# Interleaved decode attention: PSUM tile assignment in the prompt heads, KV page prefetch, and the queue for the convolution state load

A Trainium2 kernel in Tile, reviewed for correctness before it was run.

## The reference

~~~python
import jax, jax.numpy as jnp
from jax import lax
import numpy as np
D_MODEL = 2048
BATCH = 1
SEQ = 512
DEPTH = 1
DEC_BATCH = 8
DEC_SEQ = 8
PAST_LEN = 2048
PAGE_SIZE = 128
N_HEADS = 8
HEAD_DIM = 128
ATT_WIDTH = N_HEADS * HEAD_DIM
CONV_WIDTH = D_MODEL - ATT_WIDTH
CONV_K = 31
D_FF = 4 * D_MODEL
PLE_DIM = 256
Q_BLOCK = 128
EPS = 1e-6
IN_WIDTH = 3 * ATT_WIDTH + N_HEADS + 2 * CONV_WIDTH
FORGET_BIAS_MIN = 3.0
FORGET_BIAS_MAX = 10.0
kernel_name = 'fox_conformer_hybrid_step'
def rms_norm(x, g):
    xf = x.astype(jnp.float32)
    y = xf * lax.rsqrt(jnp.mean(xf * xf, axis=-1, keepdims=True) + EPS)
    return (y * g.astype(jnp.float32)).astype(x.dtype)
def layer_norm(x, g, b):
    xf = x.astype(jnp.float32)
    mu = jnp.mean(xf, axis=-1, keepdims=True)
    xc = xf - mu
    y = xc * lax.rsqrt(jnp.mean(xc * xc, axis=-1, keepdims=True) + EPS)
    return (y * g.astype(jnp.float32) + b.astype(jnp.float32)).astype(x.dtype)
def mixer_inputs(x, g_mix, w_in, b_f):
    h = rms_norm(x, g_mix) @ w_in
    B, L = x.shape[0], x.shape[1]
    q, k, v, f_logit, c_in = jnp.split(
        h, [ATT_WIDTH, 2 * ATT_WIDTH, 3 * ATT_WIDTH, 3 * ATT_WIDTH + N_HEADS], axis=-1)
    q = q.reshape(B, L, N_HEADS, HEAD_DIM)
    k = k.reshape(B, L, N_HEADS, HEAD_DIM)
    v = v.reshape(B, L, N_HEADS, HEAD_DIM)
    logf = jax.nn.log_sigmoid((f_logit + b_f).astype(jnp.float32))
    u = c_in[..., :CONV_WIDTH] * jax.nn.sigmoid(c_in[..., CONV_WIDTH:])
    return q, k, v, logf, u
def fox_attention_prompt(q, k, v, logf):
    B, L = q.shape[0], q.shape[1]
    scale = HEAD_DIM ** -0.5
    c = jnp.cumsum(logf, axis=1).transpose(0, 2, 1)
    kpos = jnp.arange(L)
    def block(i):
        start = i * Q_BLOCK
        qs = lax.dynamic_slice_in_dim(q, start, Q_BLOCK, axis=1)
        cq = lax.dynamic_slice_in_dim(c, start, Q_BLOCK, axis=2)
        s = jnp.einsum('bqhd,bkhd->bhqk', qs, k).astype(jnp.float32) * scale
        s = s + cq[..., :, None] - c[..., None, :]
        qpos = start + jnp.arange(Q_BLOCK)
        s = jnp.where(kpos[None, :] <= qpos[:, None], s, -jnp.inf)
        p = jax.nn.softmax(s, axis=-1).astype(v.dtype)
        return jnp.einsum('bhqk,bkhd->bqhd', p, v)
    out = lax.map(block, jnp.arange(L // Q_BLOCK))
    return out.transpose(1, 0, 2, 3, 4).reshape(B, L, N_HEADS, HEAD_DIM)
def fox_attention_sample(q, k_new, v_new, logf_new, k_past, v_past, logf_past):
    T = q.shape[1]
    P = k_past.shape[1]
    scale = HEAD_DIM ** -0.5
    lp = logf_past.astype(jnp.float32)
    r_past = (lax.cumsum(lp, axis=1, reverse=True) - lp).transpose(0, 2, 1)
    cn = jnp.cumsum(logf_new, axis=1).transpose(0, 2, 1)
    s_past = jnp.einsum('bqhd,bkhd->bhqk', q, k_past).astype(jnp.float32) * scale
    s_past = s_past + cn[..., :, None] + r_past[..., None, :]
    s_new = jnp.einsum('bqhd,bkhd->bhqk', q, k_new).astype(jnp.float32) * scale
    s_new = s_new + cn[..., :, None] - cn[..., None, :]
    causal = jnp.arange(T)[None, :] <= jnp.arange(T)[:, None]
    s_new = jnp.where(causal, s_new, -jnp.inf)
    p = jax.nn.softmax(jnp.concatenate([s_past, s_new], axis=-1), axis=-1).astype(v_new.dtype)
    return (jnp.einsum('bhqk,bkhd->bqhd', p[..., :P], v_past)
            + jnp.einsum('bhqk,bkhd->bqhd', p[..., P:], v_new))
def conv_heads(u_ext, conv_w, conv_b, ln_g, ln_b):
    y = lax.conv_general_dilated(
        u_ext, conv_w[:, None, :], window_strides=(1,), padding='VALID',
        dimension_numbers=('NWC', 'WIO', 'NWC'), feature_group_count=CONV_WIDTH)
    y = layer_norm(y + conv_b, ln_g, ln_b)
    return jax.nn.silu(y)
def finish_layer(x, attn, conv_y, pe, g_attn_out, w_out, g_mlp, w_up, w_down, g_ple, w_ple, w_ple_gate):
    B, L = x.shape[0], x.shape[1]
    attn = rms_norm(attn, g_attn_out.reshape(N_HEADS, HEAD_DIM)).reshape(B, L, ATT_WIDTH)
    x = x + jnp.concatenate([attn, conv_y], axis=-1) @ w_out
    hid = jnp.square(jax.nn.relu(rms_norm(x, g_mlp) @ w_up))
    x = x + hid @ w_down
    gate = jax.nn.sigmoid(rms_norm(x, g_ple) @ w_ple_gate)
    return x + (pe @ w_ple) * gate
def setup_inputs(seed: int = 0) -> dict:
    key = jax.random.key(seed)
    ks = jax.random.split(key, 32)
    n_pages = PAST_LEN // PAGE_SIZE
    n_used = DEC_BATCH * n_pages
    n_phys = (5 * n_used + 3) // 4
    f32 = jnp.float32
    nrm = lambda k, shape, s: (jax.random.normal(k, shape, f32) * s).astype(f32)
    perm = jax.random.permutation(ks[0], n_phys)[:n_used]
    page_table = perm.reshape(DEC_BATCH, n_pages).astype(jnp.int32)
    bias_base = jnp.linspace(FORGET_BIAS_MIN, FORGET_BIAS_MAX, N_HEADS, dtype=f32)
    cache_logf = jax.nn.log_sigmoid(
        bias_base + 0.5 * jax.random.normal(ks[5], (DEPTH, n_phys, PAGE_SIZE, N_HEADS), f32))
    return {
        'x_prompt': nrm(ks[1], (BATCH, SEQ, D_MODEL), 1.0),
        'x_sample': nrm(ks[2], (DEC_BATCH, DEC_SEQ, D_MODEL), 1.0),
        'cache_k': nrm(ks[3], (DEPTH, n_phys, PAGE_SIZE, N_HEADS, HEAD_DIM), 1.0),
        'cache_v': nrm(ks[4], (DEPTH, n_phys, PAGE_SIZE, N_HEADS, HEAD_DIM), 1.0),
        'cache_logf': cache_logf.astype(f32),
        'state_conv': nrm(ks[6], (DEPTH, DEC_BATCH, CONV_K - 1, CONV_WIDTH), 0.5),
        'page_table': page_table,
        'p_prompt': nrm(ks[7], (DEPTH, BATCH, SEQ, PLE_DIM), 1.0),
        'p_sample': nrm(ks[8], (DEPTH, DEC_BATCH, DEC_SEQ, PLE_DIM), 1.0),
        'w_in': nrm(ks[9], (DEPTH, D_MODEL, IN_WIDTH), D_MODEL ** -0.5),
        'b_f': bias_base[None, :] + nrm(ks[10], (DEPTH, N_HEADS), 0.2),
        'conv_w': nrm(ks[11], (DEPTH, CONV_K, CONV_WIDTH), CONV_K ** -0.5),
        'conv_b': nrm(ks[12], (DEPTH, CONV_WIDTH), 0.01),
        'conv_ln_g': 1.0 + nrm(ks[13], (DEPTH, CONV_WIDTH), 0.1),
        'conv_ln_b': nrm(ks[14], (DEPTH, CONV_WIDTH), 0.01),
        'g_attn_out': 1.0 + nrm(ks[15], (DEPTH, ATT_WIDTH), 0.1),
        'w_out': nrm(ks[16], (DEPTH, D_MODEL, D_MODEL), D_MODEL ** -0.5),
        'g_mix': 1.0 + nrm(ks[17], (DEPTH, D_MODEL), 0.1),
        'g_mlp': 1.0 + nrm(ks[18], (DEPTH, D_MODEL), 0.1),
        'w_up': nrm(ks[19], (DEPTH, D_MODEL, D_FF), D_MODEL ** -0.5),
        'w_down': nrm(ks[20], (DEPTH, D_FF, D_MODEL), D_FF ** -0.5),
        'g_ple': 1.0 + nrm(ks[21], (DEPTH, D_MODEL), 0.1),
        'w_ple': nrm(ks[22], (DEPTH, PLE_DIM, D_MODEL), PLE_DIM ** -0.5),
        'w_ple_gate': nrm(ks[23], (DEPTH, D_MODEL, D_MODEL), D_MODEL ** -0.5),
        'g_final': 1.0 + nrm(ks[24], (D_MODEL,), 0.1),
    }
def reference(x_prompt, x_sample, cache_k, cache_v, cache_logf, state_conv, page_table,
              p_prompt, p_sample, w_in, b_f, conv_w, conv_b, conv_ln_g, conv_ln_b,
              g_attn_out, w_out, g_mix, g_mlp, w_up, w_down, g_ple, w_ple, w_ple_gate, g_final):
    dec_b, n_pages = page_table.shape
    page = cache_k.shape[2]
    past = n_pages * page
    xp, xs = x_prompt, x_sample
    kp, vp, lfp, cvp = [], [], [], []
    ksm, vsm, lfs, cvs = [], [], [], []
    for l in range(DEPTH):
        post = (g_attn_out[l], w_out[l], g_mlp[l], w_up[l], w_down[l], g_ple[l], w_ple[l], w_ple_gate[l])
        q, k, v, logf, u = mixer_inputs(xp, g_mix[l], w_in[l], b_f[l])
        attn = fox_attention_prompt(q, k, v, logf)
        u_ext = jnp.concatenate([jnp.zeros((u.shape[0], CONV_K - 1, CONV_WIDTH), u.dtype), u], axis=1)
        cy = conv_heads(u_ext, conv_w[l], conv_b[l], conv_ln_g[l], conv_ln_b[l])
        xp = finish_layer(xp, attn, cy, p_prompt[l], *post)
        kp.append(k); vp.append(v); lfp.append(logf); cvp.append(u_ext[:, -(CONV_K - 1):])
        q, k, v, logf, u = mixer_inputs(xs, g_mix[l], w_in[l], b_f[l])
        k_past = cache_k[l][page_table].reshape(dec_b, past, N_HEADS, HEAD_DIM)
        v_past = cache_v[l][page_table].reshape(dec_b, past, N_HEADS, HEAD_DIM)
        lf_past = cache_logf[l][page_table].reshape(dec_b, past, N_HEADS)
        attn = fox_attention_sample(q, k, v, logf, k_past, v_past, lf_past)
        u_ext = jnp.concatenate([state_conv[l].astype(u.dtype), u], axis=1)
        cy = conv_heads(u_ext, conv_w[l], conv_b[l], conv_ln_g[l], conv_ln_b[l])
        xs = finish_layer(xs, attn, cy, p_sample[l], *post)
        ksm.append(k); vsm.append(v); lfs.append(logf); cvs.append(u_ext[:, -(CONV_K - 1):])
    y_prompt = rms_norm(xp, g_final)
    y_sample = rms_norm(xs, g_final)
    return (y_prompt, y_sample,
            jnp.stack(kp), jnp.stack(vp), jnp.stack(lfp), jnp.stack(cvp),
            jnp.stack(ksm), jnp.stack(vsm), jnp.stack(lfs), jnp.stack(cvs))
_drawn_inputs = setup_inputs
def setup_inputs(seed=0):
    import zlib
    import numpy as np
    out = dict(_drawn_inputs(seed))
    spreads = {}
    factors = {'conv_b': 8.0, 'conv_ln_b': 8.0, 'g_ple': 4.895}
    for name, (base, spread) in spreads.items():
        noise = np.random.default_rng([zlib.crc32(name.encode()), seed]).standard_normal(out[name].shape)
        drawn = base * np.exp(spread * noise) if base else spread * noise
        out[name] = __import__('jax').numpy.asarray(drawn.astype(out[name].dtype))
    for name, factor in factors.items():
        out[name] = (out[name] * factor).astype(out[name].dtype)
    return out
~~~

## The kernel before

This version deadlocked:

~~~text
DeadlockException: Deadlock detected!
Tile cvt_4801 (needed by I-4803, InstTensorScalarPtr from kernel.py::672) is waiting for a slot of tag 'cvt' (without tag= or offset=, a tile's tag is its name) of pool 'sm' (bufs=1); all of that tag's slots are held by cvt_4797.
Tile us_8800 (needed by I-8802, InstDMACopy from kernel.py::652) is waiting for a slot of tag 'us' (without tag= or offset=, a tile's tag is its name) of pool 'hd' (bufs=2); all of that tag's slots are held by us_4651, us_6248.
Tile O_3364 (needed by I-3365, InstMatmult from kernel.py::505) is waiting for a slot of tag 'O' (without tag= or offset=, a tile's tag is its name) of pool 'po' (bufs=1); all of that tag's slots are held by O_3230.
Tile pT_3434 (needed by I-3435, InstActivation from kernel.py::501) is waiting for a slot of tag 'pT' (without tag= or offset=, a tile's tag is its name) of pool 'hd' (bufs=1); all of that tag's slots are held by pT_3287.
Tile T_3465 (needed by I-3466, InstMatmult from kernel.py::577) is waiting for a slot of tag 'T' (without tag= or offset=, a tile's tag is its name) of pool 'pt' (bufs=1); all of that tag's slots are held by T_3431.
Tile kv_3443 (needed by I-3446, InstDMACopy from kernel.py::541) is waiting for a slot of tag 'kv' (without tag= or offset=, a tile's tag is its name) of pool 'dec' (bufs=5); all of that tag's slots are held by kv_3214, kv_3221, kv_3305, kv_3312, kv_3436.
[cut]
~~~

Parts that the change does not touch are left out, as marked.

~~~python
from collections import deque
from contextlib import ExitStack, nullcontext
import numpy as np
import concourse.bass as bass
import concourse.tile as tile
from concourse import mybir
F32 = mybir.dt.float32
F32R = mybir.dt.float32r
I32 = mybir.dt.int32
AF = mybir.ActivationFunctionType
ALU = mybir.AluOpType
AX = mybir.AxisListType
PSUM = bass.MemoryType.PSUM
DRAM = bass.MemoryType.DRAM
NR = 576
NPR = 512
HR = 288
KT = 16
NH = 8
NB = 8
NPG = 16
EPS = 1e-6
SCALE = 128.0 ** -0.5
NEG = -1.0e30
DOWN_FIRST = (2, 2, 2, 3, 3, 4, 4, 5)
OUT_ORDER = (0, 1, 4, 5, 6, 7, 2, 3)
C_ID, C_NMASK, C_KEEP = 0, 128, 640
C_TRIU, C_SLOW, C_MASK = 640, 768, 896
C_SEL16 = 1024
C_SELU = 1032
C_M16 = C_SELU + 512
C_M128 = C_M16 + 2
C_TRIS = C_M128 + 2
C_BM = C_TRIS + 32
C_T2 = C_BM + 8
C_END = C_T2 + 64
def const_pack():
# ... lines 38 to 58 left out
    for r in range(64):
# ... lines 60 to 62 left out
        for k in range(64):
            c[r, C_T2 + k] = (r % 8) <= (k % 8)
    return c
def f(ap):
    return ap.bitcast(F32)
class Shift:
    def __init__(self, t, off):
        self.t, self.off = t, off
    def __getitem__(self, i):
        p, c = i
        return self.t[p, c.start - self.off:c.stop - self.off]
class WStream:
    AHEAD = 2
# ... lines 76 to 78 left out
    def dma(self, i):
        if i < len(self.srcs) and i not in self.raw:
            t = self.pool.tile([128, 8, 128], F32, name="wraw", tag="wraw", bufs=3)
            self.nc.scalar.dma_start(t, self.srcs[i])
            self.raw[i] = t
    def prep(self, c):
        if c >= 2 * len(self.srcs) or c in self.hl:
            return
        self.dma(c // 2)
        src = self.raw[c // 2][:, 4 * (c % 2):4 * (c % 2) + 4, :]
        hi = self.pool.tile([128, 4, 128], F32R, name="whi", tag="whi", bufs=3)
        lo = self.pool.tile([128, 4, 128], F32R, name="wlo", tag="wlo", bufs=3)
# ... lines 91 to 94 left out
    def get(self):
# ... lines 96 to 98 left out
        self.at += 1
        return self.hl[c]
class Kern:
    def __init__(self, tc, a):
# ... lines 103 to 107 left out
    def rsqrt(self, pool, out, ms, shape, tag, t=None):
        nc = self.nc
        if t is None:
            t = pool.tile(shape, F32, name=f"rq{tag}", tag=f"rq{tag}")
# ... lines 112 to 124 left out
    def build(self):
        tc, nc, a = self.tc, self.nc, self.a
        with ExitStack() as top:
            dram = top.enter_context(tc.tile_pool(name="dram", bufs=1, space=DRAM))
            self.am = [dram.tile([128, 2, NR], F32, name=f"am{j}") for j in range(8)]
            self.ypre = [dram.tile([128, NR], F32, name=f"ypre{j}") for j in range(8)]
            self.pl = [dram.tile([128, 2, NR], F32, name=f"pl{j}") for j in range(8)]
            self.x1 = [dram.tile([128, 2, NR], F32, name=f"x1_{j}") for j in range(8)]
            self.x2 = [dram.tile([128, 2, NR], F32, name=f"x2_{j}") for j in range(8)]
            self.x3 = [dram.tile([128, 2, NR], F32, name=f"x3_{j}") for j in range(8)]
            self.up_in = [dram.tile([128, 7, HR], F32, name=f"ui{j}") for j in range(8)]
            self.gate_in = [dram.tile([128, 7, HR], F32, name=f"gi{j}") for j in range(8)]
            self.down_in = [dram.tile([128, 7, HR], F32, name=f"di{j}") for j in range(32)]
            cst = top.enter_context(tc.tile_pool(name="cst", bufs=1))
            self.ones = cst.tile([128, 128], F32, name="ones")
            nc.gpsimd.memset(self.ones, 1.0)
            self.es2 = top.enter_context(ExitStack())
            self.vecs = cst.tile([128, 4, KT], F32, name="vecs")
# ... lines 143 to 149 left out
    def phase1(self):
        tc, nc, a = self.tc, self.nc, self.a
        with ExitStack() as es:
            P = lambda name, bufs, **k: es.enter_context(tc.tile_pool(name=name, bufs=bufs, **k))
# ... lines 154 to 162 left out
            S_ = lambda: ps_.tile([128, 512], F32, name="S", tag="S")
            T_ = lambda: pt_.tile([128, 512], F32, name="T", tag="T")
            O_ = lambda: po_.tile([128, 512], F32, name="O", tag="O")
            U_ = lambda: pu.tile([128, 2, 512], F32, name="U", tag="U")
            self.S_, self.T_, self.O_, self.U_ = S_, T_, O_, U_
            xs = ExitStack()
            xp = xs.enter_context(tc.tile_pool(name="xp", bufs=1, side="right"))
            self.xh = [xp.tile([128, 2, NR], F32R, name=f"xh{j}") for j in range(8)]
            self.xl = [xp.tile([128, 2, NR], F32R, name=f"xl{j}") for j in range(8)]
            ck = c1.tile([128, C_KEEP], F32, name="ck")
# ... lines 173 to 175 left out
            pti = c1.tile([1, 128], I32, name="pti")
            nc.scalar.dma_start(pti, a["page_table"].rearrange("b p -> (b p)")[None, :])
            self.pti = pti
            bfb = c1.tile([128, 8], F32, name="bfb")
            nc.scalar.dma_start(bfb, a["b_f"].broadcast_to([128, 8]))
            cv = c1.tile([128, 8, 34], F32, name="cv")
            nc.scalar.dma_start(cv, a["convp"])
            self.cv = cv
            gat = c1.tile([128, 8], F32, name="gat")
# ... lines 185 to 189 left out
            xqp = xq.enter_context(tc.tile_pool(name="xq", bufs=1))
            for h in range(8):
                order.append(("h", h))
                order += {0: [("c", 0)], 4: [("c", 1)], 5: [("c", 2)], 7: [("c", c) for c in range(3, 8)]}.get(h, [])
            tiles = []
            for kind, i in order:
                tiles += [i, 8 + i, 16 + i] if kind == "h" else [24 + i, 32 + i]
            srcs = [a["w_ple"][q] for q in range(4)] + [a["w_main"][t][:, j:j + 8, :] for t in tiles for j in (0, 8)]
            self.ws = WStream(nc, w1, srcs)
            acc = hd.tile([128, NR], F32, name="xacc", tag="q", bufs=2)
            acc2 = hd.tile([128, NR], F32, name="xacc2", tag="q", bufs=2)
            ple = self.ple(xqp)
            next(ple)
            for j in range(8):
                raw = xqp.tile([128, 2, NR], F32, name="xraw", tag="xraw", bufs=2)
                nc.sync.dma_start(raw, a["x"][:, 2 * j:2 * j + 2, :])
                for i in range(2):
                    g = self.g_mix[:, 2 * j + i:2 * j + i + 1]
# ... lines 208 to 211 left out
                sq = xqp.tile([128, 2, NR], F32, name="xsq", tag="xsq", bufs=1)
                nc.scalar.activation(sq, raw, AF.Square)
                if j == 0:
                    nc.gpsimd.tensor_copy(acc, sq[:, 0, :])
                    nc.vector.tensor_copy(acc2, sq[:, 1, :])
                else:
                    nc.gpsimd.tensor_tensor(acc, acc, sq[:, 0, :], ALU.add)
                    nc.vector.tensor_tensor(acc2, acc2, sq[:, 1, :], ALU.add)
            for _ in ple:
                pass
            rb = c1.tile([128, NR], F32, name="rb")
            nc.vector.tensor_tensor(acc, acc, acc2, ALU.add)
            yt = xqp.tile([128, 2, NR], F32, name="xyt", tag="xsq", bufs=1)
            self.bcast_rstd(S_, yt[:, 0, :], yt[:, 1, :], acc, rb, 2048.0)
            xq.close()
            stp = st.enter_context(tc.tile_pool(name="stp", bufs=1, reuse_waits="tile"))
            self.stp = stp
            cs = stp.tile([128, C_END - C_KEEP], F32, name="cs")
# ... lines 230 to 232 left out
            identR = c1.tile([128, 128], F32R, name="identR")
            nc.vector.tensor_copy(identR, self.ident)
            maskR = c1.tile([128, 128], F32R, name="maskR")
            nc.vector.tensor_copy(maskR, col(C_MASK))
            sel16R = c1.tile([16, 8], F32R, name="sel16R")
            nc.vector.tensor_copy(sel16R, cp[:16, C_SEL16:C_SEL16 + 8])
            selUR = c1.tile([128, 4, 128], F32R, name="selUR")
# ... lines 240 to 242 left out
            self.q_s = c1.tile([128, 8, 88], F32, name="q_s")
            nc.gpsimd.memset(self.q_s[:, :, 64:], 0.0)
            self.k_s = c1.tile([128, 8, 64], F32, name="k_s")
            self.v_s = c1.tile([64, 8, 128], F32, name="v_s")
            self.att_s = c1.tile([128, 8, 64], F32, name="att_s")
            self.ysum = c1.tile([128, NR], F32, name="ysum")
            self.PTs = []
            for i in range(2):
                t = c1.tile([128, 152], F32, name=f"PTs{i}")
                nc.gpsimd.memset(t[:, 128:], 0.0)
                self.PTs.append(t)
            self.PTn = c1.tile([64, 56], F32, name="PTn")
            nc.gpsimd.memset(self.PTn[:, 32:], 0.0)
# ... lines 256 to 259 left out
            def tick():
# ... lines 261 to 267 left out
                if self.dec_gen is not None:
                    credit[0] += self.dec_rate
                    while credit[0] >= 1.0 and (done[0] < 15 * 8 or hb["h"] == 7):
                        credit[0] -= 1.0
                        done[0] += 1
# ... lines 273 to 278 left out
            for kind, i in order:
                if kind == "h":
# ... lines 281 to 286 left out
                    hb["h"] = i
                    side.append((self.prompt_head(i, dict(hb)), 2))
                    if i == 3:
                        while side and len(side) > 1:
                            tick()
                        st.close()
                        self.dec = es.enter_context(tc.tile_pool(name="dec", bufs=1, reuse_waits="tile"))
                        self.dec_gen = self.decode()
                        self.dec_rate = 2.1
                else:
                    for j in range(2):
                        run(self.gemm_tile(lambda u, j=j, ct=i: self.evac_cin(u, j, ct, hb)))
                    side.append((self.conv_tile(i, hb["ue"], hb["us"]), 1))
            xs.close()
            self.open2()
            print("units done", done[0] / 15)
            while side:
                tick()
            print("units done", done[0] / 15)
            live = [self.conv_norm(), self.dec_gen]
            while live:
                for g in list(live):
                    try:
# ... lines 310 to 312 left out
            for j in range(4):
                nc.sync.dma_start(self.am[j][:, :, NPR:], self.att_s[:, 2 * j:2 * j + 2, :])
    def mm6(self, u, wh, wl, xh, xl, first, last):
        for n, (w, x) in enumerate(((wh, xh), (wh, xl), (wl, xh))):
# ... lines 317 to 330 left out
    def f_proj(self, bfb):
        nc, a, c1, sm, cp = self.nc, self.a, self.c1, self.stp, self.cp
        wf = sm.tile([128, KT, 8], F32, name="wf")
        nc.scalar.dma_start(wf, a["w_f"])
        wfr = sm.tile([128, KT, 16], F32R, name="wfr")
# ... lines 336 to 345 left out
        fT = sm.tile([16, NR], F32, name="fT")
# ... lines 347 to 349 left out
        for rt in range(5):
            m = 128 if rt < 4 else 64
            nc.tensor.transpose(t[:m, rt * 16:rt * 16 + 16], fT[:, rt * 128:rt * 128 + m], self.ident[:16, :16])
        fn = sm.tile([128, 5, 16], F32, name="fn")
# ... lines 354 to 356 left out
        z = sm.tile([128, 5, 8], F32, name="z")
        nc.vector.tensor_tensor(z, fn[:, :, :8], fn[:, :, 8:], ALU.add)
        nc.vector.tensor_tensor(z, z, bfb[:, None, :].broadcast_to([128, 5, 8]), ALU.add)
        e = sm.tile([128, 5, 8], F32, name="e_")
        s = sm.tile([128, 5, 8], F32, name="s_")
        s2 = sm.tile([128, 5, 8], F32, name="s2_")
        pz = sm.tile([128, 5, 8], F32, name="pz_")
# ... lines 364 to 374 left out
        lf = c1.tile([128, 5, 8], F32, name="lf")
        nc.vector.tensor_scalar(z, z, 0.0, None, ALU.min)
        nc.vector.scalar_tensor_tensor(lf, pz, -2.0, z, ALU.mult, ALU.add)
        nc.sync.dma_start(a["o_logf"], lf)
        yield
        triu, ones = cp[:, C_TRIU:C_TRIU + 128], self.ones
        t = self.T_()
        for qt in range(4):
            for jt in range(qt + 1):
                nc.tensor.matmul(t[:, qt * 8:qt * 8 + 8], triu if jt == qt else ones, lf[:, jt, :],
                                 start=(jt == 0), stop=(jt == qt))
        cn = c1.tile([128, 4, 8], F32, name="cn")
        nc.vector.tensor_copy(cn.rearrange("p a b -> p (a b)"), t[:, :32])
        self.cnat = cn
        ld = sm.tile([128, 4, 2, 8], F32, name="ld")
# ... lines 390 to 392 left out
        for qt in range(4):
            for jt in range(qt + 1):
                nc.tensor.matmul(t[:16, qt * 128:qt * 128 + 128], ld[:, jt, :, :].rearrange("p a b -> p (a b)"),
                                 triu if jt == qt else ones, start=(jt == 0), stop=(jt == qt))
        self.cb = c1.tile([16, 512], F32R, name="cb")
        self.hilo_rows(sm, self.cb, t[:16, :], 16, 512, -1.0, cp[:16, C_M16:C_M16 + 1], cp[:16, C_M16 + 1:C_M16 + 2])
        yield
        LB = sm.tile([64, 8, 8], F32, name="LB")
# ... lines 401 to 407 left out
        self.cns = c1.tile([128, 16], F32, name="cns")
        nc.vector.tensor_copy(self.cns, t[:, :16])
        LD = sm.tile([64, 2, 8, 2, 4], F32, name="LD")
# ... lines 411 to 415 left out
        self.Rn = c1.tile([128, 64], F32R, name="Rn")
        self.hilo_rows(sm, self.Rn, t[:, :64], 128, 64, -1.0, cp[:, C_M128:C_M128 + 1], cp[:, C_M128 + 1:C_M128 + 2])
    def hilo_rows(self, pool, out, src, p, n, sign, mh, ml):
        nc = self.nc
        v = pool.tile([128, 512], F32, name="hr_v", tag="hr_v")
        h = pool.tile([128, 512], F32R, name="hr_h", tag="hr_h")
# ... lines 422 to 426 left out
    def past_bias(self):
        tc, nc, a, c1, cp = self.tc, self.nc, self.a, self.c1, self.cp
        self.R = c1.tile([128, 2048], F32R, name="R")
        with tc.tile_pool(name="pb", bufs=1, reuse_waits="tile") as pb:
            idx = pb.tile([128, 1], I32, name="idx")
            nc.gpsimd.dma_start(idx, a["page_table"].rearrange("b p -> (b p)")[:, None])
            lfg = pb.tile([128, 1024], F32, name="lfg")
            nc.gpsimd.indirect_dma_start(lfg, None, a["cache_logf"], bass.IndirectOffsetOnAxis(ap=idx[:, :1], axis=0))
            L = pb.tile([128, NPG, 128], F32, name="L")
            Lv = L.rearrange("k p (g b i h) -> k p g b i h", g=2, b=8, i=2)
            lv = lfg.rearrange("q (k h) -> q k h", h=8)
            for h in range(8):
                t = self.S_()
                nc.tensor.transpose(t[:, :128], lv[:, :, h], self.ident)
                for i in range(2):
                    dst = Lv[:, :, h // 4, :, i, h % 4]
                    nc.vector.tensor_copy(dst, t[:, :128].rearrange("k (b p) -> k p b", b=8))
            suf = pb.tile([128, NPG, 128], F32, name="suf")
            nc.gpsimd.memset(suf[:, NPG - 1, :], 0.0)
            for pg in range(NPG - 2, -1, -1):
                nc.gpsimd.tensor_tensor(suf[:, pg, :], suf[:, pg + 1, :], L[:, pg + 1, :], ALU.add)
            for c in range(4):
                t = self.S_()
                for p4 in range(4):
                    pg = c * 4 + p4
# ... lines 452 to 456 left out
    def evac_qkv(self, u, nm, h, hb):
        nc, a = self.nc, self.a
        t = self.hd.tile([128, NR], F32, name=nm, tag=nm, bufs=2 if nm != "v" else 1)
        tv, rv = t.rearrange("p (a b) -> p a b", a=2), self.rb.rearrange("p (a b) -> p a b", a=2)
        if nm == "q":
            nc.vector.scalar_tensor_tensor(tv, u[:, :, :HR], SCALE, rv, ALU.mult, ALU.mult)
            nc.gpsimd.tensor_copy(self.q_s[:, h, :64], t[:, NPR:])
        else:
            nc.vector.tensor_tensor(tv, u[:, :, :HR], rv, ALU.mult)
            nc.gpsimd.dma_start(a["o_k" if nm == "k" else "o_v"][:, h, :], t)
            if nm == "k":
                nc.gpsimd.tensor_copy(self.k_s[:, h, :], t[:, NPR:])
        hb[nm] = t
    def prompt_head(self, h, hb):
# ... lines 471 to 475 left out
        vn = hd.tile([128, 4, 128], F32, name="vn", tag="va", bufs=2)
# ... lines 477 to 481 left out
        o = hd.tile([128, 4, 128], F32, name="o", tag="o")
        l4 = sm.tile([128, 4], F32, name="l4", tag="l4")
        for qt in range(4):
            n = (qt + 1) * 128
            s = self.S_()
            nc.tensor.matmul(s[:, :n], self.sel16R[:, h:h + 1].broadcast_to([16, 128]), self.cb[:, :n], start=True, stop=False)
            nc.tensor.matmul(s[:, n - 128:n], self.identR, self.maskR, start=False, stop=False)
            nc.tensor.matmul(s[:, :n], q[:, qt * 128:qt * 128 + 128], k[:, :n], start=False, stop=True)
            yield
            p = hd.tile([128, 512], F32, name="p", tag="p", bufs=2)
            mx = sm.tile([128, 1], F32, name="mx", tag="mx")
            nc.vector.tensor_scalar(p[:, :n], s[:, :n], self.cnat[:, qt, h:h + 1], None, ALU.add, ALU.max, accum_out=mx)
            nc.vector.tensor_scalar(mx, mx, -1.0, None, ALU.mult)
            nc.scalar.activation(p[:, :n], p[:, :n], AF.Exp, bias=mx, accum_out=l4[:, qt:qt + 1])
            yield
            t = self.T_()
            for kb in range(qt + 1):
                nc.tensor.transpose(t[:, kb * 128:kb * 128 + 128], p[:, kb * 128:kb * 128 + 128], self.ident)
            pT = hd.tile([128, 512], F32, name="pT", tag="pT", bufs=1)
            nc.scalar.activation(pT[:, :n], t[:, :n], AF.Copy)
            yield
            op = self.O_()
            for kb in range(qt + 1):
                nc.tensor.matmul(op[:, :128], pT[:, kb * 128:kb * 128 + 128], vn[:, kb, :], start=(kb == 0), stop=(kb == qt))
            rl = sm.tile([128, 1], F32, name="rl", tag="rl")
            nc.vector.reciprocal(rl, l4[:, qt:qt + 1])
            nc.scalar.activation(o[:, qt, :], op[:, :128], AF.Copy, scale=rl)
            yield
        ss = sm.tile([128, 4], F32, name="ss", tag="ss")
        jk = hd.tile([128, 128], F32, name="jk", tag="jk")
        for qt in range(4):
            nc.scalar.activation(jk, o[:, qt, :], AF.Square, accum_out=ss[:, qt:qt + 1])
        nc.vector.tensor_scalar(ss, ss, 1.0 / 128.0, EPS, ALU.mult, ALU.add)
        rs = sm.tile([128, 4], F32, name="rs", tag="rs")
# ... lines 516 to 518 left out
        t = self.T_()
        for qt in range(4):
            nc.tensor.transpose(t[:, qt * 128:qt * 128 + 128], o[:, qt, :], self.ident)
        am = hd.tile([128, 512], F32, name="amt", tag="va", bufs=2)
        nc.scalar.activation(am, t, AF.Copy, scale=self.gat[:, h:h + 1])
        nc.gpsimd.dma_start(self.am[h // 2][:, h % 2, :NPR], am)
    def decode(self):
        tc, nc, a, dec, sm = self.tc, self.nc, self.a, self.dec, self.sm
        issued = deque()
        tiles = {}
        def load(n):
            if n >= 64 or n in tiles:
                return
            u, c = n // 4, n % 4
            g, b = u // 8, u % 8
            ts = []
            for i in range(4):
                if i % 2 == 0:
                    ts.append(dec.tile([128, 2, 2, 4, 128], F32, name="kv", tag="kv", bufs=5))
                e = b * NPG + c * 4 + i
                with tc.issue_after(issued.popleft()) if len(issued) >= 6 else nullcontext():
                    r = nc.sync.value_load(self.pti[0:1, e:e + 1])
                d = nc.sync.dma_start(ts[-1][:, i % 2].rearrange("p k h c -> p (k h c)"),
                                      a["cache_kv"][bass.ds(r, 1), g].rearrange("o p c -> p (o c)"))
                issued.append(d.ins)
            tiles[n] = ts
        def soft(s, w, mx, l):
            nm = sm.tile([128, 1], F32, name="dnm", tag="dnm")
            nc.vector.tensor_scalar(nm, mx, -1.0, None, ALU.mult)
            nc.scalar.activation(s[:, :w], s[:, :w], AF.Exp, bias=nm, accum_out=l)
        load(0)
        load(1)
        for n in range(64):
            u, c = n // 4, n % 4
            g, b = u // 8, u % 8
            base, i4 = 32 * (u // 4), u % 4
            load(n + 1)
            load(n + 2)
            kv = tiles.pop(n)
            if c == 0:
                mx = sm.tile([128, 5], F32, name="dmx", tag="dmx")
                l5 = sm.tile([128, 5], F32, name="dl5", tag="dl5")
                o = self.O_()
            cnc = self.cns[:, u:u + 1]
            s = self.S_()
            nc.tensor.matmul(s, self.selUR[base:base + 32, i4, :], self.R[base:base + 32, c * 512:c * 512 + 512],
                             start=True, stop=False)
            for i in range(2):
                for h in range(4):
                    nc.tensor.matmul(s[32 * h:32 * h + 32, i * 256:i * 256 + 256].rearrange("p (a b) -> p a b", a=2),
                                     self.q_s[:, 4 * g + h, b * 8:b * 8 + 32], kv[i][:, :, 0, h, :],
                                     start=False, stop=(i == 1))
            p = dec.tile([128, 512], F32, name="dp", tag="dp", bufs=2)
# ... lines 572 to 577 left out
            PT = self.PTs[n % 2]
            nc.scalar.activation(PT[:, :128].rearrange("p (a q) -> p a q", q=8),
                                 t.rearrange("p (a q) -> p a q", q=32)[:, :, :8], AF.Copy)
            if c == 3:
                s = self.S_()
                nc.tensor.matmul(s[:, :64], self.selUR[base:base + 32, i4, :], self.Rn[base:base + 32, :],
                                 start=True, stop=False)
# ... lines 585 to 587 left out
                pn = sm.tile([128, 64], F32, name="dpn", tag="dpn")
# ... lines 589 to 592 left out
            for i in range(4):
                for h in range(4):
                    e = (i * 4 + h) * 8
                    nc.tensor.matmul(o[32 * h:32 * h + 32, c * 128:c * 128 + 128], PT[:, e:e + 32],
                                     kv[i // 2][:, i % 2, 1, h, :], start=(i == 0), stop=(i == 3))
            yield
            if c < 3:
# ... lines 600 to 604 left out
            ml = sm.tile([128, 1], F32, name="dml", tag="dml")
            nc.vector.tensor_reduce(ml, mx, AX.X, ALU.max)
            nc.vector.tensor_scalar(ml, ml, -1.0, None, ALU.mult)
            al = sm.tile([128, 5], F32, name="dal", tag="dal")
# ... lines 609 to 613 left out
            yield
            on_ = self.S_()
            for h in range(4):
                nc.tensor.matmul(on_[32 * h:32 * h + 32, :128], self.PTn[:, h * 8:h * 8 + 32], self.v_s[:, 4 * g + h, :],
                                 start=True, stop=True)
            on = sm.tile([128, 128], F32, name="don", tag="don")
            nc.vector.tensor_scalar(on, o[:, :128], al[:, 0:1], None, ALU.mult)
            for j in range(1, 5):
                src = o[:, j * 128:j * 128 + 128] if j < 4 else on_[:, :128]
                nc.vector.scalar_tensor_tensor(on, src, al[:, j:j + 1], on, ALU.mult, ALU.add)
            jk = self.hd.tile([128, 128], F32, name="djk", tag="jk")
            ss = sm.tile([128, 1], F32, name="dss", tag="dss")
            nc.scalar.activation(jk, on, AF.Square, accum_out=ss)
            nc.vector.tensor_scalar(ss, ss, 1.0 / 128.0, EPS, ALU.mult, ALU.add)
            rs = sm.tile([128, 1], F32, name="drs", tag="drs")
# ... lines 629 to 637 left out
    def evac_cin(self, u, i, ct, hb):
        nc, a, hd = self.nc, self.a, self.hd
        rv = self.rb.rearrange("p (a b) -> p a b", a=2)
        if i == 0:
            t = hd.tile([128, NR], F32, name="cval", tag="q", bufs=2)
            nc.vector.tensor_tensor(t.rearrange("p (a b) -> p a b", a=2), u[:, :, :HR], rv, ALU.mult)
            hb["val"] = t
            return
        z = hd.tile([128, NR], F32, name="cgate", tag="k", bufs=2)
        nc.vector.tensor_tensor(z.rearrange("p (a b) -> p a b", a=2), u[:, :, :HR], rv, ALU.mult)
        nc.scalar.activation(z, z, AF.Sigmoid)
        ue = hd.tile([128, 542], F32, name="ue", tag="p", bufs=2)
        us = hd.tile([128, 8, 38], F32, name="us", tag="us", bufs=2)
        nc.gpsimd.memset(ue[:, :30], 0.0)
        nc.gpsimd.dma_start(us[:, :, :30], a["state"][:, ct, :, :])
        nc.vector.tensor_tensor(ue[:, 30:], hb["val"][:, :NPR], z[:, :NPR], ALU.mult)
        nc.vector.tensor_tensor(us[:, :, 30:], hb["val"][:, NPR:].rearrange("p (b q) -> p b q", b=8),
                                z[:, NPR:].rearrange("p (b q) -> p b q", b=8), ALU.mult)
        nc.gpsimd.dma_start(a["o_convp"][:, ct, :], ue[:, 512:])
        nc.gpsimd.dma_start(a["o_convs"][:, ct, :, :], us[:, :, 8:])
        hb["ue"], hb["us"] = ue, us
    def conv_tile(self, ct, ue, us):
        nc, hd = self.nc, self.hd
        y = hd.tile([128, NR], F32, name="y", tag="va", bufs=2)
        ys = y[:, NPR:].rearrange("p (b q) -> p b q", b=8)
        for j in range(31):
            w = self.cv[:, ct, j:j + 1]
            b = self.cv[:, ct, 31:32]
            t = self.sm.tile([128, 8, 8], F32, name="cvt", tag="cvt", bufs=1)
            if j == 0:
                nc.vector.tensor_scalar(y[:, :NPR], ue[:, :NPR], w, b, ALU.mult, ALU.add)
                nc.gpsimd.tensor_scalar(ys, us[:, :, :8], w, b, ALU.mult, ALU.add)
            else:
                nc.vector.scalar_tensor_tensor(y[:, :NPR], ue[:, j:j + NPR], w, y[:, :NPR], ALU.mult, ALU.add)
                nc.gpsimd.tensor_scalar(t, us[:, :, j:j + 8], w, None, ALU.mult)
                nc.gpsimd.tensor_tensor(ys, ys, t, ALU.add)
            if j % 4 == 3:
                yield
        nc.gpsimd.dma_start(self.ypre[ct], y)
        if ct == 0:
            nc.gpsimd.tensor_copy(self.ysum, y)
        else:
            nc.gpsimd.tensor_tensor(self.ysum, self.ysum, y, ALU.add)
    def conv_norm(self):
        nc, hd, t2 = self.nc, self.hd, self.t2
        def load(ct):
            y = t2.tile([128, 2, NR], F32, name="yl", tag="b", bufs=4)
            nc.sync.dma_start(y[:, 0, :], self.ypre[ct])
            nc.sync.dma_start(y[:, 1, :], self.ypre[ct + 1])
            return y
        mu = hd.tile([128, NR], F32, name="mu", tag="q", bufs=2)
        acc = hd.tile([128, NR], F32, name="vacc", tag="q", bufs=2)
        yield
        for r in range(2):
            s = self.S_()
            nc.tensor.matmul(s[:, :HR], self.ones, self.ysum[:, r * HR:(r + 1) * HR], start=True, stop=True)
            nc.vector.tensor_scalar(mu[:, r * HR:(r + 1) * HR], s[:, :HR], 1.0 / 1024.0, None, ALU.mult)
        for c in range(4):
            y = load(2 * c)
            nc.vector.tensor_tensor(y, y, mu[:, None, :].broadcast_to([128, 2, NR]), ALU.subtract)
            sq = t2.tile([128, 2, NR], F32, name="lsq", tag="b", bufs=4)
            nc.scalar.activation(sq, y, AF.Square)
            if c == 0:
                nc.gpsimd.tensor_tensor(acc, sq[:, 0, :], sq[:, 1, :], ALU.add)
            else:
                for i in range(2):
                    nc.gpsimd.tensor_tensor(acc, acc, sq[:, i, :], ALU.add)
            yield
        rs = hd.tile([128, NR], F32, name="lrs", tag="k", bufs=2)
        ms = hd.tile([128, NR], F32, name="lms", tag="k", bufs=2)
        tq = hd.tile([128, NR], F32, name="ltq", tag="v", bufs=1)
        self.bcast_rstd(self.S_, ms, tq, acc, rs, 1024.0)
        yield
        for c in range(4):
            y = load(2 * c)
            nc.vector.tensor_tensor(y, y, mu[:, None, :].broadcast_to([128, 2, NR]), ALU.subtract)
            nc.vector.tensor_tensor(y, y, rs[:, None, :].broadcast_to([128, 2, NR]), ALU.mult)
            for i in range(2):
                ct = 2 * c + i
                nc.vector.tensor_scalar(y[:, i, :], y[:, i, :], self.cv[:, ct, 32:33], self.cv[:, ct, 33:34], ALU.mult, ALU.add)
            e = t2.tile([128, 2, NR], F32, name="lsg", tag="b", bufs=4)
            nc.scalar.activation(e, y, AF.Sigmoid)
            nc.vector.tensor_tensor(y, y, e, ALU.mult)
            nc.sync.dma_start(self.am[4 + c], y)
            yield
    def ple(self, lp):
        nc, a = self.nc, self.a
        raw = lp.tile([128, 2, NR], F32, name="praw", tag="xraw", bufs=2)
        nc.sync.dma_start(raw, a["p"])
        self.ws.prep(0)
        ph = lp.tile([128, 2, NR], F32R, name="ph")
        pl = lp.tile([128, 2, NR], F32R, name="plo")
# ... lines 730 to 732 left out
        for q in range(8):
            hi, lo = self.ws.get()
            pr = lp.tile([128, 2, NR], F32, name="plt", tag="plt", bufs=1)
            for n in range(2):
# ... lines 737 to 740 left out
                if n == 0:
                    nc.scalar.activation(dst, u[:, :, :HR], AF.Copy)
                else:
                    nc.vector.tensor_copy(dst, u[:, :, :HR])
            nc.sync.dma_start(self.pl[q], pr)
            yield
    PRODS = ((0, 1, 0), (5, 5, 4), (6, 0, 5), (4, 4, 3), (1, 2, 1), (2, 6, 2), (3, 3, 6))
    def open2(self):
        tc, es = self.tc, self.es2
        P = lambda name, bufs, **k: es.enter_context(tc.tile_pool(name=name, bufs=bufs, reuse_waits="tile", **k))
        self.w2 = P("w2", 3, side="right")
        self.t2 = P("t2", 1, side="right")
    def phase2(self):
        tc, nc, a = self.tc, self.nc, self.a
        es = self.es2
        P = lambda name, bufs, **k: es.enter_context(tc.tile_pool(name=name, bufs=bufs, reuse_waits="tile", **k))
# ... lines 757 to 761 left out
        self.P_ = lambda: pp.tile([128, 512], F32, name="P", tag="P")
        t2 = self.t2
        rb = aux.tile([128, NR], F32, name="rb2")
        acc = aux.tile([128, NR], F32, name="acc2")
        BC = [128, 2, NR]
        buf = lambda name: t2.tile([128, 2, NR], F32, name=name, tag="b", bufs=4)
        def squares(p, x):
            sq = buf("sq2")
            nc.scalar.activation(sq, x, AF.Square)
            if first[0]:
                first[0] = False
                nc.vector.tensor_tensor(acc, sq[:, 0, :], sq[:, 1, :], ALU.add)
            else:
                for i in range(2):
                    nc.vector.tensor_tensor(acc, acc, sq[:, i, :], ALU.add)
# ... lines 777 to 781 left out
        def pairbuf(src):
            r = buf("rp")
            nc.sync.dma_start(r, src)
            return r
        def operands(c, g, dst):
            if g is not None:
# ... lines 788 to 791 left out
            T = buf("T").rearrange("p a (b n) -> p (a b) n", b=2)
            self.tsums(T, c, nc.gpsimd)
            nc.sync.dma_start(dst[:, 0, :], c[:, 0, :HR])
            nc.sync.dma_start(dst[:, 1:3, :].rearrange("p a n -> p (a n)"), c[:, 1, :])
            nc.sync.dma_start(dst[:, 3:, :], T)
        def fin_out(p, c, final):
            r = pairbuf(a["x"][:, 2 * p:2 * p + 2, :])
            nc.vector.tensor_tensor(c, c, r, ALU.add)
            nc.sync.dma_start(self.x1[p], c)
            operands(c, self.g_mlp[:, 2 * p:2 * p + 2], self.up_in[p])
            squares(p, c)
# ... lines 803 to 807 left out
        def fin_down(p, c, final):
            nc.vector.tensor_tensor(xacc[p], xacc[p], c, ALU.add)
            if final:
                nc.sync.dma_start(self.x2[p], xacc[p])
                operands(xacc[p], self.g_ple[:, 2 * p:2 * p + 2], self.gate_in[p])
                squares(p, xacc[p])
        kept = {}
        def fin_gate(p, c, final):
# ... lines 816 to 822 left out
            else:
                x3 = aux.tile([128, 2, NR], F32, name="x3k", tag=f"xa{p}")
                kept[p] = x3
            nc.vector.tensor_tensor(x3, c, r, ALU.add)
            if p < 6:
                nc.sync.dma_start(self.x3[p], x3)
            squares(p, x3)
        ring = lambda: self.xsp.tile([128, 2, 7, HR], F32R, name="xs", tag="xs")
        x8 = lambda j: aux.tile([128, 2, 7, HR], F32R, name="xs8", tag=f"x{j}")
        store = lambda j: x8(j) if j >= 6 else ring()
        wsrc = (a["w_out"], a["w_up"], a["w_down"], a["w_gate"])
        segs = [(0, p, 0, 8) for p in range(8)] + [(1, p, 0, 8) for p in range(32)]
        ends = [[e for e in range(e0, 32, 5) if e < 31] + [32] for e0 in DOWN_FIRST]
        for r in range(8):
            for p in range(8):
                if r < len(ends[p]):
                    segs.append((2, p, ends[p][r - 1] if r else 0, ends[p][r]))
        segs += [(3, p, 0, 8) for p in range(8)]
        fins = (fin_out, fin_up, fin_down, fin_gate)
        slots = {}
        def mk(g, j):
            if g == 0:
                slots[g, j] = self.slot_of_pair(store(j), self.am[OUT_ORDER[j]])
            else:
                src = (self.up_in, self.down_in, self.gate_in)[g - 1][j]
                slots[g, j] = self.slot(ring() if g == 2 else store(j), src)
        quadlist = [(si, k) for si, sg in enumerate(segs) for k in range(sg[2], sg[3])]
        lastuse, seg0 = {}, {}
# ... lines 851 to 855 left out
        hooks = {}
        hook = lambda t, fn: hooks.setdefault(t, []).append(fn)
        seq = [(0, j) for j in range(6)] + [(1, j) for j in range(6)] + [(2, j) for j in range(32)] + [(3, j) for j in range(6)]
        for n in range(6, len(seq)):
            g, j = seq[n]
            t = lastuse[seq[n - 6]]
# ... lines 862 to 864 left out
        for g in (1, 3):
            for j in (6, 7):
                t = segend[lastseg[g - 1, j]] + 1
                if g == 1:
                    t = max(t, lastuse[0, j])
                hook(min(t, segend[lastseg[g - 1, 7]]), lambda g=g, j=j: late.append((g, j)))
        late = []
        def load_x1():
            big = [aux.tile([128, 3, 2, NR], F32, name="xa", tag=f"x{j}") for j in (6, 7)]
            for p in range(8):
                t = big[p // 3][:, p % 3] if p < 6 else aux.tile([128, 2, NR], F32, name="xa", tag=f"xa{p}")
                nc.sync.dma_start(t, self.x1[p])
                xacc.append(t)
        hook(lastuse[1, 7], load_x1)
        again = {}
        def reload():
            for p in range(6):
                y = self.xsp.tile([128, 2, NR], F32, name="y3", tag="xs")
                nc.sync.dma_start(y, self.x3[p])
                again[p] = y
        hook(lastuse[3, 5], reload)
        loads = []
        for g, p, k0, k1 in segs:
            for k in range(k0, k1, 2):
                m = min(2, k1 - k)
                loads.append((wsrc[g][p][:, k:k + m], m))
        W = QStream(self, loads)
        for j in range(8):
            mk(0, j)
        pend = []
        for t, (si, k) in enumerate(quadlist):
# ... lines 896 to 907 left out
            if pend:
                pend.pop()()
            for fn in hooks.get(t, ()):
                fn()
            if k == k1 - 1:
# ... lines 913 to 916 left out
                if g in (0, 2) and p == 7 and final:
# ... lines 918 to 920 left out
                    late.clear()
                else:
                    pend.append(finish)
        for fn in pend:
            fn()
        for p in range(8):
            y = kept[p] if p >= 6 else again[p]
            for i in range(2):
                gv = self.g_fin[:, 2 * p + i:2 * p + i + 1]
# ... lines 930 to 941 left out
    def slot_of_pair(self, s, src):
        nc, t2 = self.nc, self.t2
        rp = t2.tile([128, 2, NR], F32, name="rp", tag="b", bufs=4)
        nc.sync.dma_start(rp, src)
        hi, lo = s[:, 0], s[:, 1]
        T = t2.tile([128, 4, HR], F32, name="Ts", tag="b", bufs=4)
# ... lines 948 to 954 left out
    def slot(self, s, src):
        nc, t2 = self.nc, self.t2
        hi, lo = s[:, 0], s[:, 1]
        for i, n in ((0, 3), (3, 4)):
            r = t2.tile([128, 4, HR], F32, name="ro", tag="b", bufs=4)
# ... lines 960 to 963 left out
    def combine(self, pr):
        nc, t2 = self.nc, self.t2
        q = lambda i: pr[i][:, :HR]
        c = t2.tile([128, 2, NR], F32, name="c", tag="c", bufs=1)
        c11, c12, c21, c22 = c[:, 0, :HR], c[:, 0, HR:], c[:, 1, :HR], c[:, 1, HR:]
        t1 = c11
        t5 = t2.tile([128, 2, HR], F32, name="t5", tag="t5")
        t5, w = t5[:, 0, :], t5[:, 1, :]
        V = nc.vector.tensor_tensor
# ... lines 973 to 982 left out
class QStream:
    AHEAD = 2
# ... lines 985 to 988 left out
    def dma(self, l):
        if l < len(self.loads) and l not in self.raw:
            src, m = self.loads[l]
            t = self.pool.tile([128, 2, 7, 128], F32, name="w2r", tag="w2r", bufs=3)
            self.nc.sync.dma_start(t[:, :m, :4], src)
            self.raw[l] = t
    def sums(self, l):
# ... lines 996 to 1001 left out
        V = self.nc.gpsimd.tensor_tensor
# ... lines 1003 to 1006 left out
    def prep(self, q):
# ... lines 1008 to 1012 left out
        hi = self.pool.tile([128, 7, 128], F32R, name="w2h", tag="w2h", bufs=3)
        lo = self.pool.tile([128, 7, 128], F32R, name="w2l", tag="w2l", bufs=3)
# ... lines 1015 to 1036 left out
def layout(inp):
    g = {k: np.asarray(v) for k, v in inp.items()}
    C = np.ascontiguousarray
# ... lines 1040 to 1070 left out
OUTS = {
# ... lines 1072 to 1074 left out
def unlayout(r):
# ... lines 1076 to 1081 left out
    C = np.ascontiguousarray
# ... lines 1083 to 1087 left out
def kernel(**inputs):
# ... lines 1089 to 1093 left out
    for n, v in arrays.items():
        args[n[3:]] = nc.dram_tensor(n, v.shape, mybir.dt.from_np(v.dtype), kind="ExternalInput").ap()
    for n, s in OUTS.items():
        args[n] = nc.dram_tensor(n, s, F32, kind="ExternalOutput").ap()
# ... lines 1098 to 1102 left out
~~~

## The change

The change removes a slot deadlock between prompt-head attention and decode attention, which run interleaved while the input projection streams. The prompt head's PV product moves to the `S` tag, so the single `O` bank belongs to the decode accumulator alone. KV prefetch is counted in tiles, always `KVB` ahead and never more than the pool holds. The conv state load moves from the gpsimd queue to sync.

~~~diff
--- before.py
+++ after.py
@@ -21,8 +21,9 @@
 NPG = 16
 EPS = 1e-6
 SCALE = 128.0 ** -0.5
 NEG = -1.0e30
+KVB = 5
 DOWN_FIRST = (2, 2, 2, 3, 3, 4, 4, 5)
 OUT_ORDER = (0, 1, 4, 5, 6, 7, 2, 3)
 C_ID, C_NMASK, C_KEEP = 0, 128, 640
 C_TRIU, C_SLOW, C_MASK = 640, 768, 896
@@ -499,9 +500,9 @@
                 nc.tensor.transpose(t[:, kb * 128:kb * 128 + 128], p[:, kb * 128:kb * 128 + 128], self.ident)
             pT = hd.tile([128, 512], F32, name="pT", tag="pT", bufs=1)
             nc.scalar.activation(pT[:, :n], t[:, :n], AF.Copy)
             yield
-            op = self.O_()
+            op = self.S_()
             for kb in range(qt + 1):
                 nc.tensor.matmul(op[:, :128], pT[:, kb * 128:kb * 128 + 128], vn[:, kb, :], start=(kb == 0), stop=(kb == qt))
             rl = sm.tile([128, 1], F32, name="rl", tag="rl")
             nc.vector.reciprocal(rl, l4[:, qt:qt + 1])
@@ -524,38 +525,32 @@
         nc.gpsimd.dma_start(self.am[h // 2][:, h % 2, :NPR], am)
     def decode(self):
         tc, nc, a, dec, sm = self.tc, self.nc, self.a, self.dec, self.sm
         issued = deque()
-        tiles = {}
-        def load(n):
-            if n >= 64 or n in tiles:
-                return
-            u, c = n // 4, n % 4
-            g, b = u // 8, u % 8
-            ts = []
-            for i in range(4):
-                if i % 2 == 0:
-                    ts.append(dec.tile([128, 2, 2, 4, 128], F32, name="kv", tag="kv", bufs=5))
-                e = b * NPG + c * 4 + i
-                with tc.issue_after(issued.popleft()) if len(issued) >= 6 else nullcontext():
-                    r = nc.sync.value_load(self.pti[0:1, e:e + 1])
-                d = nc.sync.dma_start(ts[-1][:, i % 2].rearrange("p k h c -> p (k h c)"),
-                                      a["cache_kv"][bass.ds(r, 1), g].rearrange("o p c -> p (o c)"))
-                issued.append(d.ins)
-            tiles[n] = ts
+        tiles = []
+        def load(m):
+            while len(tiles) < min(m, 128):
+                n = len(tiles)
+                g, b = n // 64, n // 8 % 8
+                t = dec.tile([128, 2, 2, 4, 128], F32, name="kv", tag="kv", bufs=KVB)
+                for i in range(2):
+                    e = b * NPG + n % 8 * 2 + i
+                    with tc.issue_after(issued.popleft()) if len(issued) >= 6 else nullcontext():
+                        r = nc.sync.value_load(self.pti[0:1, e:e + 1])
+                    d = nc.sync.dma_start(t[:, i].rearrange("p k h c -> p (k h c)"),
+                                          a["cache_kv"][bass.ds(r, 1), g].rearrange("o p c -> p (o c)"))
+                    issued.append(d.ins)
+                tiles.append(t)
         def soft(s, w, mx, l):
             nm = sm.tile([128, 1], F32, name="dnm", tag="dnm")
             nc.vector.tensor_scalar(nm, mx, -1.0, None, ALU.mult)
             nc.scalar.activation(s[:, :w], s[:, :w], AF.Exp, bias=nm, accum_out=l)
-        load(0)
-        load(1)
         for n in range(64):
             u, c = n // 4, n % 4
             g, b = u // 8, u % 8
             base, i4 = 32 * (u // 4), u % 4
-            load(n + 1)
-            load(n + 2)
-            kv = tiles.pop(n)
+            load(2 * n + KVB)
+            kv = tiles[2 * n:2 * n + 2]
             if c == 0:
                 mx = sm.tile([128, 5], F32, name="dmx", tag="dmx")
                 l5 = sm.tile([128, 5], F32, name="dl5", tag="dl5")
                 o = self.O_()
@@ -648,9 +643,9 @@
         nc.scalar.activation(z, z, AF.Sigmoid)
         ue = hd.tile([128, 542], F32, name="ue", tag="p", bufs=2)
         us = hd.tile([128, 8, 38], F32, name="us", tag="us", bufs=2)
         nc.gpsimd.memset(ue[:, :30], 0.0)
-        nc.gpsimd.dma_start(us[:, :, :30], a["state"][:, ct, :, :])
+        nc.sync.dma_start(us[:, :, :30], a["state"][:, ct, :, :])
         nc.vector.tensor_tensor(ue[:, 30:], hb["val"][:, :NPR], z[:, :NPR], ALU.mult)
         nc.vector.tensor_tensor(us[:, :, 30:], hb["val"][:, NPR:].rearrange("p (b q) -> p b q", b=8),
                                 z[:, NPR:].rearrange("p (b q) -> p b q", b=8), ALU.mult)
         nc.gpsimd.dma_start(a["o_convp"][:, ct, :], ue[:, 512:])
~~~

## The check

The check is the build for the chip, then a run in the instruction-level simulator with its race detector on. The run must end, and the outputs must be finite and agree with the reference within bounds. The ways it can end:

A. it passes
B. a data race: two accesses to the same memory (SBUF, PSUM or DRAM) that nothing orders, a PSUM bank conflict among them
C. a semaphore race: a wait that different increments can meet, or an increment or clear that is not ordered with a wait and can change what the wait sees
D. deadlock or hang: instructions wait on each other for ever, whether the build finds the cycle, the simulator stops, or the run times out
E. NaN or inf turns up in an output or on the way
F. wrong values: finite, but they differ from the reference by more than the check allows
G. a read of memory that was never written or still holds another tile's data, or an access out of bounds
H. the build refuses the kernel: no space, an operand or instruction that the hardware rules do not allow, or a check of the builder such as low-precision accumulation
I. the chip stops the program with an error

## The review, before the run

**The old cycle.** Decode chunk 2 waits for `T_3465`, held by the prompt's `T_3431`. That tile waits for its copy into `pT_3434`, which waits for `pT_3287`. The reader of `pT_3287` is the matmul that needs `O_3364`, and `O` is held by decode's `O_3230` until the unit's four chunks finish. The `cvt` and `us` entries look secondary: `cvt_4797` is written from `us` alone, but its reader needs `y`, whose `va` tag sits behind the stalled prompt head. With `op = self.S_()` the edge from `O_3364` to `O_3230` is gone.

**Is a new cycle possible?** Tiles of one tag are first written in code order. If live tiles never exceed `bufs` in code order, the earliest unexecuted instruction can always get its slot. Counts in the interleaved region:

- `O`: only decode uses it in this region. One tile per unit, last read by the `on` chain before the next unit's `o`. 1 of 1.
- `S`: the prompt's `s` crosses one yield. `op` is written and read in one step, after `s` of that `qt` is dead. Decode adds at most one. Peak 2. The pool size is not shown. `T` and `O` take one bank each and `U` takes two per buffer, so two `U` buffers leave room for two `S`.
- `T`: each visible use is filled and copied out without a yield. Peak 1.
- `kv`: at trip n, `load(2 * n + KVB)` has created tiles up to 2n+4, and the live ones are 2n..2n+4. That is 5 of 5. The old code asked for six.
- `us`, `p`, `va`: with four ticks per weight tile, a conv tile's 8 steps match the 8 ticks of a `c` tile. A head's roughly 18 steps at two per tick fit the 12 ticks of the next head. That gives at most two live of each.

**KV indexing.** The old tile for chunk n, half k is now m = 2n+k. Then `n // 64` is the old u//8, `n // 8 % 8` is the old u%8, and `n % 8 * 2 + i` gives 4c+2k+i. The mapping is identical, and `tiles[2*n:2*n+2]` selects both halves. The list ends at 128 = 64×2. Keeping references is harmless, since releases follow accessors; `WStream.hl` is likewise returned without a visible pop.

**Registers on sync.** `issue_after(issued.popleft())` still ties each `value_load` to the DMA six back, so outstanding registers stay bounded. Every edge points backwards in code order.

**State load on sync.** It is a plain F32 copy with no cast or accumulate, which the Trainium skill's page "DMA: Bandwidth & Descriptors" allows on the hardware queues. The vector write of columns 30 onward and the `o_convs` read remain tracked by Tile.

**PSUM contents.** `op` starts with `start=(kb == 0)` and only `[:, :128]` is read, so an earlier score tile in that bank cannot leak in. In decode's `o`, each chunk's `start` clears written-bits over bank × quadrant but not data (Trainium skill, "PSUM — Partial Sum Buffer"). Finished column groups therefore survive.

**Uninitialised reads.** Units 8..15 need heads 4..7. The gate `done[0] < 15 * 8 or hb["h"] == 7` assumes 15 yields per unit. Three per chunk plus three at the end fits the hidden line counts. Credit accumulates while the gate is shut: about 64 ticks × 2.1 = 134 against 120. The next tick can therefore run about 16 decode steps and reach unit 8's `v_s` read. The side queue appears to be served first in `tick`, and head 7's V transposes should lie in its first step.

**Numerics.** The arithmetic is unchanged.

**Least trusted place.** The hidden yields: `tick`, the `S` pool size, and the `v_s` write against the unit-8 burst.

A 0.74, B 0.03, C 0.01, D 0.10, E 0.02, F 0.03, G 0.04, H 0.02, I 0.01.

Forecast: A

## The result

The version passed the check.

## Why

**What the earlier run decides.** The first version's message contains a closed chain. Taking the numbers as creation order, `kv_3214` and `kv_3221` stand just before `O_3230`, with only `mx` and `l5` between. That is therefore a `c == 0` trip. Each later trip adds one `kv` pair, so `kv_3305`/`kv_3312` belong to `c == 1`, and `kv_3436`/`kv_3443` with `T_3465` to `c == 2` of the same unit.

In code order the tiles are `O_3230` (decode), `pT_3287` (prompt), `O_3364` (prompt), `T_3431` and `pT_3434` (prompt), then `T_3465` (decode).
- `O_3364` waits for the earlier `O_3230`. Its last reads come after `T_3465` in code, because `o` collects all four chunks.
- `T_3465` waits for the earlier `T_3431`, which is freed by the copy into `pT_3434`.
- `pT_3434` waits for the earlier `pT_3287`, which is freed by the product that fills `O_3364`.

Only the first edge points forward in code, and it closes the cycle.

**Why `op = self.S_()` holds.** The edge to `O_3230` no longer exists. `op` is filled, scaled out by `nc.scalar.activation(o[:, qt, :], op[:, :128], AF.Copy, scale=rl)` and dead before the next `yield`. The prompt's score tile crosses one `yield`, but its reader, the `tensor_scalar` into `p`, precedes `op` in code. For `op` as the waiter, the prompt's own score tile releases through an instruction already behind it. The reader of decode's `s` stands in lines left out, and a decode `s` created while the prompt's score tile crosses its `yield` needs a second slot. Splitting the product from its evacuation with a `yield` would have left `op` open across decode steps too, though not at the same time as that `qt`'s score tile.

**`O`.** In the printed lines of the interleaved attention, decode alone now takes it. The next unit's `o` waits for the previous unit's `on` chain, which is earlier in code.

**`kv`.** At trip n, `load(2 * n + KVB)` has created tiles up to 2n+4. Chunk n reads 2n and 2n+1, so 2n to 2n+4 are live: five tiles for `bufs=KVB`. A new tile takes a slot last read in trip n-1. The old loop asked for chunks n, n+1 and n+2, which is six tiles. Its sixth write, `kv_3443`, stood before the last reads of `kv_3214` in code. That wait alone need not hang, because `T_3465` does not need `kv_3443`. A target of `2 * n + KVB + 1` would have brought the forward wait back.

**Page indices.** Old chunk n, half k is new tile m = 2n+k. `n // 64`, `n // 8 % 8` and `n % 8 * 2 + i` give the old g, b and page. A slice such as `tiles[n:n + 2]` would have paired wrong pages, which gives wrong values if the run ends; it would also have put six tiles live at trip 1 (tiles 1 to 6).

**Values in PSUM.** `start=(kb == 0)` opens each `op` group and only its first 128 columns are read, so old scores in the bank cannot enter. The four column groups of decode's `o` share a bank. The Trainium skill's PSUM page says a group start clears written-bits and keeps data, so finished groups survive.

**State load.** Moving `us` to `nc.sync` keeps the same tile, so the later reads are still ordered behind it.

**Not settled.** Three edits were made together, and no run with one left out is shown; whether the `kv` or `us` edit was needed is not run. The message is cut, so how `cvt` and `us` hung on the chain is inference: `ys` lies in a tile of tag `va`, whose slots the prompt heads also use. The size of the `S` pool and most of the body of `tick` are left out.

## On a chip

A run on a chip is not run. The Trainium skill's PSUM page says that a bank collision there ends in an error status and can corrupt data; the prompt product now shares the `S` banks with the scores of both attentions, and keeping the engines apart rests on the semaphores that Tile generates. Whether the sync queue keeps pace with the KV pages and the state load together is a timing question on which nothing is shown.

## The review in hindsight

The forecast was right. The deciding step was following the printed waits to one edge, "the edge from `O_3364` to `O_3230` is gone", and then testing for a new cycle with a rule: no tag may have more live tiles in code order than it has slots. The `kv` count of "5 of 5", against six before, and the index mapping were both worked out in numbers and stand.

The weaker step is the line on `us`, `p` and `va`. It joins tick counts per weight tile, which rest on lines left out, with yields that can be counted: seven in `conv_tile`, four per `qt` in the prompt head. "At most two live of each" is therefore an estimate. It does not show how the prompt's `p` and the convolution's `ue`, which share tag `p`, add up. The pass shows that no deadlock arose, not that the count was exact. The review named the hidden yields as its least trusted place, which fits.

## What to carry to other kernels

When two interleaved generators share slot pools, look for a tile that one holds across many yields, and check whether the other must take a slot of the same tag to make progress. Give the long-lived accumulator a tag of its own, and keep the short-lived tile's fill and last read in one step. Count prefetch in the unit the pool allocates, and check that the live tiles in code order do not exceed `bufs`. When such a count is regrouped, map old indices to new ones with numbers, because a slip there can give wrong values without a deadlock.
